# A change to a kernel

A Trainium2 kernel in raw Bass. Each change is traced through the code before it is run; then its result is given, and at the end why.

## The inputs

From the reference program:

~~~python
D_MODEL = 1024
BATCH = 1
SEQ = 1024
DEPTH = 1
DEC_BATCH = 8
DEC_SEQ = 8
PAST_LEN = 1024
PAGE_SIZE = 128
H_M = 4
DH_M = D_MODEL // 2 // H_M
W_M = H_M * DH_M
H_S = 8
DH_S = D_MODEL // 2 // H_S
W_S = H_S * DH_S
N_IN = 4 * W_M + 2 * H_M + 3 * W_S
MLSTM_CHUNK = 64
SB_QBLOCK = 128
SB_BIAS_INIT = -7.0
GATE_SOFTCAP = 15.0
PEER_HEADS = 8
PEER_NKEYS = 128
PEER_NEXPERTS = PEER_NKEYS * PEER_NKEYS
PEER_DKEY = 256
PEER_TOPK = 16
PEER_BLOCK = 128
EPS = 1e-6
kernel_name = 'hymba_mlstm_stickbreak_peer_step'
~~~

The reference program's inputs, by name, type and shape:

~~~text
x_prompt: float32 [1, 1024, 1024]
x_sample: float32 [8, 8, 1024]
cache_sb_k: float32 [1, 80, 128, 8, 64]
cache_sb_v: float32 [1, 80, 128, 8, 64]
state_mlstm_C: float32 [1, 8, 4, 128, 128]
state_mlstm_n: float32 [1, 8, 4, 128]
state_mlstm_m: float32 [1, 8, 4]
page_table: int32 [8, 8]
c_prompt: float32 [1, 1024]
c_sample: float32 [8, 1024]
w_ada: float32 [1, 1024, 6144]
b_ada: float32 [1, 6144]
norm_mix_g: float32 [1, 1024]
norm_ffn_g: float32 [1, 1024]
w_in: float32 [1, 1024, 3592]
b_gates: float32 [1, 8]
qnorm_g: float32 [1, 8, 64]
knorm_g: float32 [1, 8, 64]
sb_bias: float32 [1, 8]
mlstm_head_g: float32 [1, 4, 128]
w_out: float32 [1, 1024, 1024]
w_query: float32 [1, 1024, 2048]
sub_keys_a: float32 [1, 128, 128]
sub_keys_b: float32 [1, 128, 128]
expert_u: float32 [1, 16384, 1024]
expert_v: float32 [1, 16384, 1024]
~~~

## The kernel

This version passes the check below. Parts that the changes do not touch are left out, as marked.

~~~python
from contextlib import ExitStack
import numpy as np
import concourse.bass as bass
from concourse import mybir
ALU = mybir.AluOpType
ACT = mybir.ActivationFunctionType
AX = mybir.AxisListType
F32 = mybir.dt.float32
BF16 = mybir.dt.bfloat16
I32 = mybir.dt.int32
U32 = mybir.dt.uint32
ds = bass.ds
P = 128
D = 1024
KD = D // P
SEQ = 1024
NT = SEQ // P
NB = 8
SQ = 8
NS = NB * SQ
PAST = 1024
PAGE = 128
NPG = PAST // PAGE
# ... lines 24 to 26 left out
NIN = 4 * WM + 2 * HM + 3 * WS
TT = SEQ + NS
CAP = 15.0
EPS = 1e-6
HIDE = -1e30
PH, NK, DK, TK = 8, 128, 128, 16
# ... lines 33 to 38 stand in the diff
        self.sem, self.per, self.ahead = sem, per, ahead
    def at(self, k, n=None):
        return k * self.per + ((self.per if n is None else n) + self.ahead * self.per)
    def ago(self, k, n=None):
        return k * self.per + (self.per if n is None else n)
def build(nc, io):
    ctx = ExitStack()
    with ctx:
        scopes = [(ctx, [])]
        def sem(name):
            scope, held = scopes[-1]
            held.append(scope.enter_context(nc.semaphore(name)))
            return held[-1]
        def pool_dma_sem(name):
            return ctx.enter_context(nc.semaphore(name))
        def phase(run, **kw):
            with ExitStack() as scope:
                scopes.append((scope, []))
                run(**kw)
                _, held = scopes.pop()
                with nc.Block() as block:
                    @block.sync
                    def _(sp):
                        for s in held:
                            sp.sem_clear(s)
        def signal(name, per=1, ahead=0):
            return Signal(sem(name), per, ahead)
        passed = {id(e): sem(f"passed_{n}") for n, e in
                  (("pe", nc.tensor), ("act", nc.scalar), ("dve", nc.vector), ("pool", nc.gpsimd), ("sp", nc.sync))}
        def reached(eng, sig, value):
            s = sig.sem if isinstance(sig, Signal) else sig
            eng.wait_ge(s, value)
            if not isinstance(value, int):
                eng.sem_inc(passed[id(eng)], 1)
        def prime(eng, *sigs):
            for s in sigs:
                eng.sem_inc(s.sem, s.ahead * s.per)
        def dram(name, shape, dt=F32):
            return nc.dram_tensor(name, shape, dt, kind="Internal").ap()
        mod_d = dram("mod_d", (1 + NB, 6 * D))
        mix_d = dram("mix_d", ((NT + 1) * P, 4 * WM))
        sq_d = dram("sq_d", ((NT + 1) * P, WS))
        x1_d = dram("x1_d", ((NT + 1) * P, D))
        shared = dict(nc=nc, pool_dma_sem=pool_dma_sem, io=io, sem=sem, signal=signal, reached=reached, prime=prime,
                      mod_d=mod_d, mix_d=mix_d, sq_d=sq_d, x1_d=x1_d)
        outer = ExitStack()
        with outer:
            def sbo(name, shape, dt=F32):
                return outer.enter_context(nc.sbuf_tensor(name, shape, dt))
# ... lines 88 to 92 left out
            with nc.sbuf_tensor("w_in_sb", [P, KD, NIN], F32) as w_in_sb:
# ... lines 94 to 96 left out
            with nc.sbuf_tensor("cols", [P, NT + 1, P], F32) as cols, \
                 nc.sbuf_tensor("bm_rows", [HM, TT], F32) as bm_rows, \
                 nc.sbuf_tensor("carry_all", [P, HM, NT + NB], F32) as carry_all:
                shared.update(cols=cols, bm_rows=bm_rows, carry_all=carry_all)
                phase(gates, **shared)
                phase(prompt_mix, **shared)
# ... lines 103 to 112 stand in the diff
    with ExitStack() as ctx:
        sb = lambda n, s, d=F32: ctx.enter_context(nc.sbuf_tensor(n, s, d))
        ps = lambda n, s, d=F32: ctx.enter_context(nc.psum_tensor(n, s, d))
# ... lines 116 to 127 left out
        b_in = [pool_dma_sem(f"b_ada_in{i}") for i in range(2)]
        ident_done, silu_step, c_turned, c_copied = sem("ident_done"), sem("silu_step"), sem("c_turned"), sem("c_copied")
        mod_summed, mod_added, mod_stored = sem("mod_summed"), sem("mod_added"), [pool_dma_sem(f"mod_stored{i}") for i in range(2)]
# ... lines 131 to 210 left out
def load_rows(eng, dst, mod_d, col, sample):
    if sample:
        src = mod_d[1:1 + NB, col:col + D].unsqueeze(1).broadcast_to([NB, SQ, D])
    else:
        src = mod_d[0:1, col:col + D].broadcast_to([P, D])
    return eng.dma_start(dst, src)
def projection(nc, io, sem, signal, reached, prime, mod_d, mix_d, sq_d, ident, w_in_sb, w_in_loaded, gate_rows, **_):
    with ExitStack() as ctx:
        sb = lambda n, s, d=F32: ctx.enter_context(nc.sbuf_tensor(n, s, d))
        ps = lambda n, s, d=F32: ctx.enter_context(nc.psum_tensor(n, s, d))
# ... lines 221 to 231 left out
        gt = sb("gt", [P, 4, 2 * HM])
# ... lines 233 to 256 left out
        def _(sp):
# ... lines 258 to 272 left out
            def store(k, sample):
                rows = NS if sample else P
                flat = lambda a: a.rearrange("a b t h d -> (a b t) (h d)")
                out_at, here = (ds(0, rows) if sample else ds(k * P, rows)), ds(k * P, rows)
                dst = [sq_d[here, :], flat(io["k_sample" if sample else "k_prompt"])[out_at, :],
                       flat(io["v_sample" if sample else "v_prompt"])[out_at, :]]
                dst += [mix_d[here, j * WM:(j + 1) * WM] for j in range(4)]
                for n, (sig, rise) in enumerate([(staged_dve, 1), (staged_dve, 2), (read_act, 1), (read_act, 2),
                                                 (read_act, 3), (read_act, 4), (staged_dve, 3)]):
                    reached(sp, sig, sig.at(k, rise))
                    sp.dma_start(dst[n], stage[0:rows, n, :]).then_inc(stored.sem, 16)
# ... lines 284 to 292 left out
        def _(pe):
            prime(pe, proj)
            pe.wait_ge(w_in_loaded, 16)
            def turn(k):
                reached(pe, h_done, h_done.at(k))
                for j in range(KD):
                    t = pe.transpose(ps_t[:, j, :], h[:, j * P:(j + 1) * P], ident[:, :])
                t.then_inc(h_turned.sem, 1)
# ... lines 301 to 433 left out
    NCH = NT + NB
    with ExitStack() as ctx:
        sb = lambda n, s, d=F32: ctx.enter_context(nc.sbuf_tensor(n, s, d))
        ps = lambda n, s, d=F32: ctx.enter_context(nc.psum_tensor(n, s, d))
# ... lines 438 to 446 left out
        stepped, exped, turned, m_out = sem("g_stepped"), sem("g_exped"), sem("g_turned"), sem("m_out")
# ... lines 448 to 530 left out
        sb = lambda n, s, d=F32: ctx.enter_context(nc.sbuf_tensor(n, s, d))
        ps = lambda n, s, d=F32: ctx.enter_context(nc.psum_tensor(n, s, d))
# ... lines 533 to 537 left out
        after = sb("after", [P, P])
# ... lines 539 to 551 left out
        junk = sb("junk", [P, P])
# ... lines 553 to 573 left out
        xr_in = signal("xr_in", 16)
# ... lines 575 to 577 left out
        y_out, x1_done, x1_stored = signal("y_out"), signal("x1_done", 1, 1), signal("x1_stored", 16, 1)
# ... lines 579 to 607 left out
            def store(k):
                reached(sp, x1_done, x1_done.at(k))
                sp.dma_start(x1_d[ds(k * P, P), :], xr[:, :]).then_inc(x1_stored.sem, 16)
# ... lines 611 to 709 left out
            def turn(k, w, h):
                if h > 0:
                    reached(pe, at_act, at_act.at(k, h))
                    reached(pe, at_dve, at_dve.at(k, h))
                reached(pe, a_done, a_done.at(k, h + 1))
                for j in range(w // P):
                    t = pe.transpose(psA[:, j * P:(j + 1) * P], A[:, h % 2, j * P:(j + 1) * P], ident[:, :])
                t.then_inc(at_out.sem, 1)
            def weigh(k, w, h, first):
                reached(pe, at_act, at_act.at(k, h + 1))
                reached(pe, at_dve, at_dve.at(k, h + 1))
                if h == 0 and not first:
                    reached(pe, hs_done, hs_done.at(k - 1))
                for j in range(w // P):
                    m = pe.matmul(psO[:, h * DS:(h + 1) * DS], AT[:, h % 2, j, :], V[:, j, h * DS:(h + 1) * DS], start=j == 0, stop=j == w // P - 1)
                m.then_inc(av_out.sem, 1)
# ... lines 726 to 934 left out
        sb = lambda n, s, d=F32: ctx.enter_context(nc.sbuf_tensor(n, s, d))
        ps = lambda n, s, d=F32: ctx.enter_context(nc.psum_tensor(n, s, d))
# ... lines 937 to 950 left out
        den, ssq, fac, junk = sb("s_den", [NS, 2, HM]), sb("s_ssq", [NS, HM]), sb("s_fac", [NS, HM]), sb("s_junk", [NS, P])
        psQ, psN, psE = ps("s_psQ", [P, 2 * HM, NS]), ps("s_psN", [P, NBH]), ps("s_psE", [P, 512])
# ... lines 953 to 977 left out
            def keep(a, pattern, base, cm, fill):
                pool.affine_select(out=a, in_=a, compare_op=ALU.is_ge, fill=fill, base=base, pattern=pattern, channel_multiplier=cm)
                pool.drain()
# ... lines 981 to 1123 left out
def sample_attention(nc, io, sem, pool_dma_sem, signal, reached, prime, mod_d, sq_d, x1_d, ident, hcat_s, **_):
    G, TK_ = NB // 2, PAST + SQ
    with ExitStack() as ctx:
        sb = lambda n, s, d=F32: ctx.enter_context(nc.sbuf_tensor(n, s, d))
        ps = lambda n, s, d=F32: ctx.enter_context(nc.psum_tensor(n, s, d))
# ... lines 1129 to 1137 left out
        pick = sb("a_pick", [P, 4, 2, 16])
# ... lines 1139 to 1146 left out
        rows, rows_g = sb("a_rows", [P, NB * NPG], I32), sb("a_rows_g", [P, 2, 2 * NPG], I32)
# ... lines 1148 to 1153 left out
        psZ, psT = ps("a_psZ", [P, 3 * 512]), [ps(f"a_psT{i}", [P, 512]) for i in range(2)]
# ... lines 1155 to 1157 left out
        k_in, v_in = (Signal(pool_dma_sem(n), 16 * 2 * NPG) for n in ("a_k_in", "a_v_in"))
# ... lines 1159 to 1165 left out
        fin_t, fin_c, y_out, x1_done, x1_kept = sem("a_fin_t"), sem("a_fin_c"), sem("a_y"), sem("a_x1"), sem("a_x1_kept")
# ... lines 1167 to 1192 left out
        def _(pool):
# ... lines 1194 to 1196 left out
            def gather(which):
                pages, dst, sig = ((pages_k, Kp, k_in), (pages_v, Vp, v_in))[which]
# ... lines 1199 to 1205 left out
            def keep(a, pattern, base, cm, op=ALU.is_ge, fill=0.0):
                pool.affine_select(out=a, in_=a, compare_op=op, fill=fill, base=base, pattern=pattern, channel_multiplier=cm)
                pool.drain()
# ... lines 1209 to 1319 left out
        def _(dve):
# ... lines 1321 to 1346 left out
            def pair(g, more=True):
# ... lines 1348 to 1356 left out
                for n in range(1, 16, 2):
                    reached(dve, k_t, k_t.at(g, n + 1))
                    dve.tensor_copy(KT[:, :, n // NPG, (n % NPG) * P:(n % NPG + 1) * P],
                                    psT[1][:, :].rearrange("p (c t) -> p c t", c=4)).then_inc(k_cv.sem, 1)
# ... lines 1361 to 1369 left out
                back = cum[:, ::-1]
# ... lines 1371 to 1386 left out
            pair(G - 1, more=False)
            dve.wait_ge(y_out, 1)
# ... lines 1389 to 1404 stand in the diff
        xp, hf, hot = sb("r_x", [P, D]), sb("hf", [P, D]), sb("r_hot", [P, D])
        qT = sb("qT", [P, 2, 4, P])
        sc = sb("scores", [P, 2, 2 * PH, NK])
# ... lines 1408 to 1412 left out
        found = sb("found", [P, 2, PH * TK])
        gates_e, gsum = sb("gates_e", [P, PH, TK]), sb("gsum", [P, PH])
# ... lines 1415 to 1418 left out
        psT, psQ, psS, psG = ps("r_psT", [P, D]), ps("r_psQ", [P, 512]), ps("r_psS", [P, 512]), ps("psG", [P, 2, GT, NK])
        mods_in, sub_in, set_up, sub_t, sub_c = sem("r_mods_in"), sem("sub_in"), sem("r_setup"), sem("sub_t"), sem("sub_c")
        x_in, x_free = signal("r_x_in", 16), signal("r_x_free")
        wq_in = [sem(f"wq_in{i}") for i in range(2)]
# ... lines 1423 to 1432 stand in the diff
            load_rows(sp, shift[:, :], mod_d, 3 * D, False).then_inc(mods_in, 16)
            def load(k):
                if k >= 1:
                    reached(sp, x_free, x_free.at(k - 1))
                if k == LAST:
                    load_rows(sp, gain[0:NS, :], mod_d, 4 * D, True).then_inc(mods_in, 16)
                    load_rows(sp, shift[0:NS, :], mod_d, 3 * D, True).then_inc(mods_in, 16)
                    sp.wait_ge(mods_in, 16 * 4)
                sp.dma_start(xp[0:rows(k), :], x1_d[k * P:k * P + rows(k), :]).then_inc(x_in.sem, 16)
            def load_query(k, g):
                if k * NG + g >= 2:
# ... lines 1444 to 1450 stand in the diff
            for n, name in enumerate(("sub_keys_a", "sub_keys_b")):
                sp.dma_start(cand2[:, n * NK:(n + 1) * NK], io[name][0]).then_inc(sub_in, 16)
# ... lines 1453 to 1455 left out
            for j in range(LAST + 2):
# ... lines 1457 to 1470 stand in the diff
        def _(pool):
            pool.iota(number_i[:, :], [[1, NK]], base=0, channel_multiplier=0)
            pool.memset(ident[:, :], 0.0)
            pool.drain()
            pool.affine_select(out=ident[:, :], in_=ident[:, :], compare_op=ALU.not_equal, fill=1.0, base=0,
# ... lines 1476 to 1483 stand in the diff
                    pool.tensor_tensor(oa[:, i % 2, :, :], oa[:, i % 2, :, :], kT[:, k % 2, 2, at].unsqueeze(2).broadcast_to([P, GT, NK]),
                                       ALU.mult).then_inc(oa_set, 1)
        @block.tensor
        def _(pe):
# ... lines 1488 to 1490 left out
            pe.transpose(psT[:, NK:2 * NK], cand2[:, NK:2 * NK], ident[:, :]).then_inc(sub_t, 1)
            pe.wait_ge(sub_c, 1)
            def queries(k, g):
                pe.wait_ge(wq_in[g % 2], 16 * (k * 2 + g // 2 + 1))
                if k * NG + g >= 1:
# ... lines 1496 to 1502 stand in the diff
                reached(pe, q_copied, q_copied.at(k, g + 1))
# ... lines 1504 to 1507 left out
                m.then_inc(sc_out.sem, 1)
# ... lines 1509 to 1516 stand in the diff
                if s == 2:
                    reached(pe, hT_a, hT_a.at(k))
                    reached(pe, hT_v, hT_v.at(k))
# ... lines 1520 to 1523 left out
            def spread(k, n):
# ... lines 1525 to 1529 left out
                for t in range(GT):
                    m = pe.matmul(psG[:, i % 2, t, :], ob[:, i % 2, t, :], oa[:, i % 2, t, :], start=True, stop=True)
# ... lines 1532 to 1549 stand in the diff
            act.preload_act_table_set(EXP_LN)
            def copy_queries(k, g):
                reached(act, q_out, q_out.at(k, g + 1))
                if k * NG + g >= 2:
                    act.wait_ge(sc_out.sem, k * NG + g - 1)
                act.activation(qT[:, g % 2, :, :], psQ[:, :].rearrange("p (j t) -> p j t", t=P), ACT.Copy).then_inc(q_copied.sem, 1)
            def copy_scores(k, g):
# ... lines 1557 to 1559 left out
                act.activation(sc[:, k % 2, 4 * g:4 * g + 4, :], psS[:, :].rearrange("p (j t) -> p j t", t=P), ACT.Copy).then_inc(sc_copied.sem, 1)
            def ask(k, s):
                if s == 0:
                    reached(act, ssq_d, ssq_d.at(k))
                    act.activation(rstd[:, :], ssq[:, :], ACT.Ln, scale=1.0 / D, bias=EPS)
                    act.drain()
# ... lines 1566 to 1572 stand in the diff
                    copy_scores(k, s - 3)
            def keep(k, n):
                i = nth(k, n)
                q, t0 = i * GT // HT, i * GT % HT
                act.wait_ge(g_out, i + 1)
                if t0 == 0 and q >= NS_:
                    act.wait_ge(g_stored[q % NS_], 16 * (q // NS_))
                act.activation(gs[:, q % NS_, :, t0:t0 + GT].rearrange("p a t -> p t a"), psG[:, i % 2, :, :], ACT.Copy).then_inc(g_kept, 1)
# ... lines 1581 to 1587 stand in the diff
                    act.activation(oa[:, i % 2, t, :], number[:, :], ACT.Abs, scale=-1.0, bias=kT[:, k % 2, 0, n * GT + t:n * GT + t + 1])
                act.drain()
# ... lines 1590 to 1596 stand in the diff
                        hot_a(j - 1, 2 * s)
                        if s > 0:
                            keep(j - 1, 2 * s - 1)
                    if j + 1 <= LAST and s > 0:
                        ask(j + 1, s)
# ... lines 1602 to 1608 stand in the diff
                    act.activation(gates_e[:, :, :], gates_e[:, :, :], ACT.Exp).then_inc(soft_a.sem, 1)
        @block.vector
        def _(dve):
            dve.wait_ge(sub_t, 1)
            dve.tensor_copy(sub[:, :, :], psT[:, 0:2 * NK].rearrange("p (a n) -> p a n", a=2)).then_inc(sub_c, 1)
# ... lines 1614 to 1657 left out
            def norm_sum(k):
                if k == 0:
                    dve.wait_ge(mods_in, 32)
# ... lines 1661 to 1666 stand in the diff
                reached(dve, rstd_d, rstd_d.at(k))
# ... lines 1668 to 1670 left out
                dve.tensor_tensor(hf[:, :], hf[:, :], shift[:, :], ALU.add).then_inc(h_d.sem, 1)
                dve.drain()
# ... lines 1673 to 1681 stand in the diff
                i, at = nth(k, n), slice(n * GT, (n + 1) * GT)
                if i >= 2:
                    dve.wait_ge(g_out, i - 1)
                dve.tensor_tensor(ob[:, i % 2, :, :], number[:, :].unsqueeze(1).broadcast_to([P, GT, NK]),
                                  kT[:, k % 2, 1, at].unsqueeze(2).broadcast_to([P, GT, NK]), ALU.is_equal).then_inc(ob_set, 1)
            def choose_end(k):
# ... lines 1688 to 1690 left out
                dve.tensor_tensor(gates_e[:, :, :], ts[:, :, :], ts[:, :, 0:1].broadcast_to([P, PH, TK]), ALU.subtract).then_inc(soft_v.sem, 1)
# ... lines 1692 to 1694 left out
                dve.reciprocal(gsum[:, :], gsum[:, :])
# ... lines 1696 to 1701 stand in the diff
                    if s == 0 and j + 1 <= LAST:
# ... lines 1703 to 1711 stand in the diff
                    if 0 <= j <= LAST:
# ... lines 1713 to 1778 stand in the diff
            pool.drain()
            pool.affine_select(out=ident[:, :], in_=ident[:, :], compare_op=ALU.not_equal, fill=1.0, base=0,
# ... lines 1781 to 1790 stand in the diff
            def turn(a, half):
                if half == 0:
                    pe.wait_ge(u_in[a % NU], 16 * (a // NU + 1))
                if a >= 1:
                    pe.wait_ge(u_kept, 2 * (a - 1) + half + 1)
                for j in range(4):
                    c = half * 4 + j
                    t = pe.transpose(psU[:, half, j * P:(j + 1) * P], u[:, a % NU, c * P:(c + 1) * P], ident[:, :])
                t.then_inc(u_turned, 1)
            def products(a, n):
                i = a * NCH + n
                if n == 0:
                    pe.wait_ge(u_kept, 2 * a + 2)
                if i >= 2:
                    pe.wait_ge(h_act, i - 1)
                for j in range(KD):
                    m = pe.matmul(psH[i % 2][:, 0:CW], uT[:, a % 2, j, :], XT[:, j, cols(n)], start=j == 0, stop=j == KD - 1)
# ... lines 1808 to 1848 stand in the diff
            def keep(a, half):
                act.wait_ge(u_turned, 2 * a + half + 1)
# ... lines 1851 to 1906 stand in the diff
        "expert_u", "expert_v"]
_OUTS = [("y_prompt", (1, SEQ, D)), ("y_sample", (NB, SQ, D)),
# ... lines 1909 to 1912 left out
def kernel(**inputs):
# ... lines 1914 to 1916 left out
    arrays, io = {}, {}
    for name in _INS:
        a = np.ascontiguousarray(inputs[name])
        arrays[f"in_{name}"] = a
        io[name] = nc.dram_tensor(f"in_{name}", a.shape, mybir.dt.from_np(a.dtype), kind="ExternalInput").ap()
    for name, shape in _OUTS:
        io[name] = nc.dram_tensor(f"out_{name}", shape, F32, kind="ExternalOutput").ap()
# ... lines 1924 to 1926 left out
~~~

## The check

Each version is built for the chip and then run in the instruction-level simulator with its race detector on. The run must end, and the outputs must be finite and agree with the reference within bounds. A version can fail by a data race, a semaphore race, a deadlock, NaN or inf, wrong values, a read of memory that it has not written, or a refusal by the build. The simulator fills memory that was never written with NaN and refuses most reads of bytes that still belong to an earlier tile.

## Change 1, to the kernel above

~~~diff
--- before.py
+++ after.py
@@ -33,6 +33,8 @@
 NE = NK * NK
 KX = PH * TK
 HT = 32
+NGA = 4
+TD = TT - NGA * P
 EXP_LN = "natural_log_exp_and_others"
 class Signal:
     def __init__(self, sem, per=1, ahead=0):
@@ -103,10 +105,14 @@
                 with nc.sbuf_tensor("hcat_s", [P, D], F32) as hcat_s:
                     phase(sample_mlstm, hcat_s=hcat_s, **shared)
                     phase(sample_attention, hcat_s=hcat_s, **shared)
-        G_d = dram("G_d", ((NT * P + NS) // HT, P, NK, HT))
-        with nc.sbuf_tensor("XT", [P, KD, TT], F32) as XT:
-            phase(routing, XT=XT, G_d=G_d, **shared)
-            phase(dense, XT=XT, G_d=G_d, **shared)
+        G_d = dram("G_d", (TD // HT, P, NK, HT))
+        hf_d = dram("hf_d", (NGA * P, D))
+        with nc.sbuf_tensor("XT", [P, KD, TD], F32) as XT, \
+             nc.sbuf_tensor("ids", [P, NGA, KX], I32) as ids, \
+             nc.sbuf_tensor("pick_gates", [P, NGA, KX], F32) as pick_gates:
+            shared.update(XT=XT, G_d=G_d, hf_d=hf_d, ids=ids, pick_gates=pick_gates)
+            phase(routing, **shared)
+            phase(apply, **shared)
 def modulation(nc, io, sem, pool_dma_sem, signal, reached, prime, mod_d, ident, w_in_sb, w_in_loaded, **_):
     NC_, CH = 6 * D // 512, 512
     NBUF = 3
@@ -1389,16 +1395,18 @@
             dve.tensor_tensor(gate_a[:, :], psO[0:NS, :, :].rearrange("p a n -> p (a n)"), gate_a[:, :], ALU.mult)
             dve.drain()
             dve.tensor_tensor(xr[:, :], gate_a[:, :], xr[:, :], ALU.add).then_inc(x1_done, 1)
-def routing(nc, io, sem, signal, reached, prime, mod_d, x1_d, XT, G_d, **_):
+def routing(nc, io, sem, signal, reached, prime, mod_d, x1_d, XT, G_d, hf_d, ids, pick_gates, **_):
     NG, GT, NS_ = 4, 8, 3
     LOW = -3e38
     LAST = NT
     rows = lambda k: P if k < NT else NS
-    groups = lambda k: rows(k) // GT
+    groups = lambda k: rows(k) // GT if k >= NGA else 0
     with ExitStack() as ctx:
         sb = lambda n, s, d=F32: ctx.enter_context(nc.sbuf_tensor(n, s, d))
         ps = lambda n, s, d=F32: ctx.enter_context(nc.psum_tensor(n, s, d))
         ident = sb("r_ident", [P, P])
+        hT_g = sb("hT_g", [P, KD, P])
+        ids_f = sb("ids_f", [P, KX])
         w_q = sb("w_query_sb", [P, 2, KD, 512])
         sub = sb("sub_keys_T", [P, 2, NK])
         gain, shift = sb("r_gain", [P, D]), sb("r_shift", [P, D])
@@ -1423,10 +1431,12 @@
         ssq_d, rstd_d, h_d, h_t, hT_a, hT_v = (signal(f"r_{n}") for n in ("ssq_d", "rstd_d", "h_d", "h_t", "hT_a", "hT_v"))
         q_out, q_copied, sc_out, sc_copied = signal("q_out", NG), signal("q_copied", NG), signal("sc_out", NG), signal("sc_copied", NG)
         soft_v, soft_a, made, made_t, kT_set = signal("soft_v"), signal("soft_a"), signal("made"), signal("made_t"), signal("kT_set")
+        hf_kept = signal("hf_kept", 16)
         oa_hot, oa_set, ob_set, g_out, g_kept = sem("oa_hot"), sem("oa_set"), sem("ob_set"), sem("g_out"), sem("g_kept")
         g_stored = [sem(f"g_stored{i}") for i in range(NS_)]
         block = ctx.enter_context(nc.Block())
-        nth = lambda k, n: k * (P // GT) + n
+        nth = lambda k, n: (k - NGA) * (P // GT) + n
+        turned = lambda k, js: hT_g[:, js, :] if k < NGA else XT[:, js, (k - NGA) * P:(k - NGA) * P + rows(k)]
         @block.sync
         def _(sp):
             load_rows(sp, gain[:, :], mod_d, 4 * D, False).then_inc(mods_in, 16)
@@ -1444,7 +1454,7 @@
                     sp.wait_ge(q_out.sem, k * NG + g - 1)
                 sp.dma_start(w_q[:, g % 2, :, :], io["w_query"][0, :, g * 512:(g + 1) * 512].rearrange("(k p) n -> p k n", p=P)).then_inc(wq_in[g % 2], 16)
             def keep(k, quarter):
-                q = k * (P // HT) + quarter
+                q = (k - NGA) * (P // HT) + quarter
                 sp.wait_ge(g_kept, nth(k, (quarter + 1) * HT // GT))
                 sp.dma_start(G_d[q], gs[:, q % NS_, :, :]).then_inc(g_stored[q % NS_], 16)
             load(0)
@@ -1457,14 +1467,17 @@
                 if j + 1 <= LAST:
                     load_query(j + 1, 0)
                     load_query(j + 1, 1)
+                if j < NGA:
+                    sp.wait_ge(h_d.sem, h_d.at(j))
+                    sp.dma_start(hf_d[j * P:(j + 1) * P, :], hf[:, :]).then_inc(hf_kept.sem, 16)
                 if j + 2 <= LAST:
                     load(j + 2)
                 for quarter in range(P // HT):
-                    if j >= 1 and quarter * HT < rows(j - 1):
+                    if j - 1 >= NGA and quarter * HT < rows(j - 1):
                         keep(j - 1, quarter)
                     if j + 1 <= LAST and quarter in (0, 1):
                         load_query(j + 1, 2 + quarter)
-            total = (LAST * P + NS) // HT
+            total = ((LAST - NGA) * P + NS) // HT
             for i in range(NS_):
                 sp.wait_ge(g_stored[i], 16 * len(range(i, total, NS_)))
         @block.gpsimd
@@ -1476,8 +1489,8 @@
                                pattern=[[-1, P]], channel_multiplier=1)
             pool.drain()
             pool.sem_inc(set_up, 1)
-            for k in range(LAST + 1):
-                reached(pool, kT_set, kT_set.at(k))
+            for k in range(NGA, LAST + 1):
+                reached(pool, kT_set, kT_set.at(k - NGA))
                 for n in range(groups(k)):
                     i, at = nth(k, n), slice(n * GT, (n + 1) * GT)
                     pool.wait_ge(oa_hot, i + 1)
@@ -1496,7 +1509,7 @@
                     pe.wait_ge(q_copied.sem, k * NG + g)
                 for c in range(4):
                     for j in range(KD):
-                        m = pe.matmul(psQ[:, c * P:c * P + rows(k)], w_q[:, g % 2, j, c * P:(c + 1) * P], XT[:, j, k * P:k * P + rows(k)],
+                        m = pe.matmul(psQ[:, c * P:c * P + rows(k)], w_q[:, g % 2, j, c * P:(c + 1) * P], turned(k, j),
                                       start=j == 0, stop=j == KD - 1)
                 m.then_inc(q_out.sem, 1)
             def score(k, g):
@@ -1509,8 +1522,8 @@
             def ask(k, s):
                 if s == 1:
                     reached(pe, h_d, h_d.at(k))
-                    if k >= 2:
-                        reached(pe, kT_set, kT_set.at(k - 2))
+                    if k - 2 >= NGA:
+                        reached(pe, kT_set, kT_set.at(k - 2 - NGA))
                     for j in range(KD):
                         t = pe.transpose(psT[:, j * P:(j + 1) * P], hf[:, j * P:(j + 1) * P], ident[:, :])
                     t.then_inc(h_t.sem, 1)
@@ -1532,18 +1545,18 @@
                 m.then_inc(g_out, 1)
             for j in range(-1, LAST + 2):
                 for s in range(PH):
-                    if s == 0 and j >= 1:
+                    if s == 0 and j - 1 >= NGA:
                         reached(pe, made, made.at(j - 1))
                         reached(pe, hT_a, hT_a.at(min(j, LAST)))
                         reached(pe, hT_v, hT_v.at(min(j, LAST)))
                         pe.transpose(psT[:, 0:P], found[:, 0, :], ident[:, :])
                         pe.transpose(psT[:, P:2 * P], found[:, 1, :], ident[:, :])
                         pe.transpose(psT[:, 2 * P:3 * P], gates_e[:, :, :].rearrange("p h k -> p (h k)"), ident[:, :]).then_inc(made_t.sem, 1)
-                    if j >= 1 and 2 * s < groups(j - 1):
+                    if j - 1 >= NGA and 2 * s < groups(j - 1):
                         spread(j - 1, 2 * s)
                     if j + 1 <= LAST:
                         ask(j + 1, s)
-                    if j >= 1 and 2 * s < groups(j - 1):
+                    if j - 1 >= NGA and 2 * s < groups(j - 1):
                         spread(j - 1, 2 * s + 1)
         @block.scalar
         def _(act):
@@ -1566,7 +1579,9 @@
                     act.activation(rstd[:, :], rstd[:, :], ACT.Exp, scale=-0.5).then_inc(rstd_d.sem, 1)
                 if s == 1:
                     reached(act, h_t, h_t.at(k))
-                    act.activation(XT[:, 0:4, k * P:k * P + rows(k)], psT[:, 0:512].rearrange("p (j t) -> p j t", t=P)[:, :, 0:rows(k)], ACT.Copy).then_inc(hT_a.sem, 1)
+                    if 1 <= k < NGA:
+                        act.wait_ge(q_out.sem, q_out.at(k - 1))
+                    act.activation(turned(k, slice(0, 4)), psT[:, 0:512].rearrange("p (j t) -> p j t", t=P)[:, :, 0:rows(k)], ACT.Copy).then_inc(hT_a.sem, 1)
                 if 2 <= s < 2 + NG:
                     copy_queries(k, s - 2)
                 if 3 <= s < 3 + NG:
@@ -1581,7 +1596,7 @@
             def hot_a(k, n):
                 i = nth(k, n)
                 if n == 0:
-                    reached(act, kT_set, kT_set.at(k))
+                    reached(act, kT_set, kT_set.at(k - NGA))
                 if i >= 2:
                     act.wait_ge(g_out, i - 1)
                 for t in range(GT):
@@ -1590,7 +1605,7 @@
                 act.activation(oa[:, i % 2, :, :], oa[:, i % 2, :, :], ACT.Relu, scale=-1.0, bias=1.0).then_inc(oa_hot, 1)
             for j in range(-1, LAST + 2):
                 for s in range(PH):
-                    spreading = j >= 1 and 2 * s < groups(j - 1)
+                    spreading = j - 1 >= NGA and 2 * s < groups(j - 1)
                     if j + 1 <= LAST and s == 0:
                         ask(j + 1, s)
                     if spreading:
@@ -1602,7 +1617,7 @@
                     if spreading:
                         hot_a(j - 1, 2 * s + 1)
                         keep(j - 1, 2 * s)
-                if j >= 1:
+                if j - 1 >= NGA:
                     keep(j - 1, groups(j - 1) - 1)
                 if 0 <= j <= LAST:
                     reached(act, soft_v, soft_v.at(j))
@@ -1661,6 +1676,8 @@
                 reached(dve, x_in, x_in.at(k))
                 if k >= 1:
                     reached(dve, h_t, h_t.at(k - 1))
+                if 1 <= k <= NGA:
+                    reached(dve, hf_kept, hf_kept.at(k - 1))
                 dve.tensor_tensor_reduce(hf[:, :], xp[:, :], xp[:, :], 1.0, 0.0, ALU.mult, ALU.add, ssq[:, :]).then_inc(ssq_d.sem, 1)
                 dve.drain()
             def norm_scale(k):
@@ -1673,9 +1690,11 @@
                 dve.sem_inc(x_free.sem, 1)
             def keep_turned(k):
                 reached(dve, h_t, h_t.at(k))
-                dve.tensor_copy(XT[:, 4:8, k * P:k * P + rows(k)], psT[:, 512:1024].rearrange("p (j t) -> p j t", t=P)[:, :, 0:rows(k)]).then_inc(hT_v.sem, 1)
+                if 1 <= k < NGA:
+                    dve.wait_ge(q_out.sem, q_out.at(k - 1))
+                dve.tensor_copy(turned(k, slice(4, 8)), psT[:, 512:1024].rearrange("p (j t) -> p j t", t=P)[:, :, 0:rows(k)]).then_inc(hT_v.sem, 1)
             def keep_picks(k):
-                reached(dve, made_t, made_t.at(k))
+                reached(dve, made_t, made_t.at(k - NGA))
                 dve.tensor_copy(kT[:, k % 2, :, :], psT[:, 0:3 * P].rearrange("p (j t) -> p j t", t=P)).then_inc(kT_set.sem, 1)
                 dve.drain()
             def hot_b(k, n):
@@ -1696,6 +1715,12 @@
                 dve.drain()
                 dve.tensor_tensor(gates_e[:, :, :], gates_e[:, :, :], gsum[:, :].unsqueeze(2).broadcast_to([P, PH, TK]), ALU.mult)
                 dve.drain()
+                if k < NGA:
+                    dve.scalar_tensor_tensor(out=ids_f[:, :], in0=found[:, 0, :], scalar=float(NK), in1=found[:, 1, :], op0=ALU.mult, op1=ALU.add)
+                    dve.tensor_copy(pick_gates[:, k, :], gates_e[:, :, :].rearrange("p h k -> p (h k)"))
+                    dve.drain()
+                    dve.tensor_copy(ids[:, k, :], ids_f[:, :])
+                    dve.drain()
                 dve.sem_inc(made.sem, 1)
             for j in range(-1, LAST + 2):
                 for s in range(PH):
@@ -1703,9 +1728,9 @@
                         norm_sum(j + 1)
                     if 0 <= j <= LAST:
                         side(j, 2 * s)
-                    if s == 0 and j >= 1:
+                    if s == 0 and j - 1 >= NGA:
                         keep_picks(j - 1)
-                    if j >= 1 and 2 * s < groups(j - 1):
+                    if j - 1 >= NGA and 2 * s < groups(j - 1):
                         hot_b(j - 1, 2 * s)
                     if s == 0 and j + 1 <= LAST:
                         norm_scale(j + 1)
@@ -1713,66 +1738,89 @@
                         side(j, 2 * s + 1)
                     if s == 1 and j + 1 <= LAST:
                         keep_turned(j + 1)
-                    if j >= 1 and 2 * s < groups(j - 1):
+                    if j - 1 >= NGA and 2 * s < groups(j - 1):
                         hot_b(j - 1, 2 * s + 1)
                     if 0 <= j <= LAST:
                         pairs(s)
                 if 0 <= j <= LAST:
                     choose_end(j)
-def dense(nc, io, sem, pool_dma_sem, signal, reached, mod_d, x1_d, XT, G_d, **_):
-    NBK, NU, NGB, CW = 8, 3, 3, TT // 4
-    NCH = TT // CW
+def apply(nc, io, sem, pool_dma_sem, mod_d, x1_d, XT, G_d, hf_d, ids, pick_gates, **_):
+    NBK, NU, NW, NY, GA = 8, 3, 9, 4, 4
+    NCH = 2
+    CW = TD // NCH
     NBLK = NK // NBK
     UNITS = NCH * KD
+    NGU, NGV, PB, LAG = 5, 4, 8, 12
+    PICKS = NGA * KX
     with ExitStack() as ctx:
         sb = lambda n, s, d=F32: ctx.enter_context(nc.sbuf_tensor(n, s, d))
         ps = lambda n, s, d=F32: ctx.enter_context(nc.psum_tensor(n, s, d))
         ident = sb("e_ident", [P, P])
-        YT = sb("YT", [P, KD, TT])
+        YT = sb("YT", [P, KD, TD])
         u = sb("e_u", [P, NU, D])
         uT = sb("e_uT", [P, 2, KD, P])
         v = sb("e_v", [P, NBK, D])
-        g = sb("e_g", [P, NGB, TT])
-        W = sb("e_W", [P, NBK, TT])
-        gate, gate_s = sb("e_gate", [P, D]), sb("e_gate_s", [NS, D])
-        x1 = sb("e_x1", [P, 2, D])
-        psU, psH, psY, psF = ps("psU", [P, 2, 512]), [ps(f"psH{i}", [P, 512]) for i in range(2)], [ps(f"psY{i}", [P, 512]) for i in range(2)], ps("psF", [P, D])
+        g = sb("e_g", [P, 2, TD // HT, GA, HT])
+        W = sb("e_W", [P, NW, TD])
+        gate = sb("e_gate", [P, D])
+        x1 = sb("e_x1", [P, D])
+        gu, gv = sb("pick_u", [P, NGU, D]), sb("pick_v", [P, NGV, D])
+        xg, acc = sb("x_rows", [P, D]), sb("acc", [P, D])
+        junk = sb("e_junk", [P, D], BF16)
+        dot, wgt = sb("pick_dot", [P, 2, PB]), sb("pick_w", [P, 2, PB])
+        psU, psH, psY = ps("psU", [P, 2, 512]), [ps(f"psH{i}", [P, 512]) for i in range(2)], [ps(f"psY{i}", [P, 512]) for i in range(NY)]
         set_up = sem("e_setup")
-        u_in, g_in = [sem(f"e_u_in{i}") for i in range(NU)], [sem(f"e_g_in{i}") for i in range(NGB)]
-        v_in = [pool_dma_sem(f"e_v_in{i}") for i in range(NBK)]
+        u_in, g_in, v_in = [sem(f"e_u_in{i}") for i in range(NU)], [sem(f"e_g_in{i}") for i in range(2)], [sem(f"e_v_in{i}") for i in range(NBK)]
         u_turned, u_kept, h_out, h_act, weighed, y_out, y_added = (sem(f"e_{n}") for n in ("u_turned", "u_kept", "h_out", "h_act", "weighed", "y_out", "y_added"))
-        gates_in, x1_in = sem("e_gates_in"), [sem(f"e_x1_in{i}") for i in range(2)]
+        gate_in, gate_s_in, x1_in = sem("e_gate_in"), sem("e_gate_s_in"), [sem(f"e_x1_in{i}") for i in range(2)]
         f_out, f_read, f_done, f_kept = sem("f_out"), sem("f_read"), sem("f_done"), [sem(f"f_kept{i}") for i in range(2)]
+        pu_in, pv_in = [pool_dma_sem(f"pick_u_in{i}") for i in range(NGU)], [pool_dma_sem(f"pick_v_in{i}") for i in range(NGV)]
+        xg_in, xr_in, y_kept = pool_dma_sem("x_rows_in"), pool_dma_sem("x1_rows_in"), pool_dma_sem("y_rows_kept")
+        dotted, acted, spent, y_set = sem("dotted"), sem("acted"), sem("spent"), sem("y_set")
         block = ctx.enter_context(nc.Block())
         u_rows = io["expert_u"][0].rearrange("(a b) d -> a b d", b=P)
         v_rows = io["expert_v"][0].rearrange("(a b) d -> a b d", b=P)
         cols = lambda n: slice(n * CW, (n + 1) * CW)
-        rows = lambda k: P if k < NT else NS
+        ND = NT + 1 - NGA
+        rows = lambda k: P if k < ND - 1 else NS
         chunk_of = lambda k: (k * P + rows(k) - 1) // CW
+        fin_x, fin_y, fin_g = lambda k: gu[:, k % 2, :], lambda k: gv[:, k % 2, :], gu[0:NS, 2, :]
+        picks_by = lambda a: min(2 * (a + 1) + UNITS * (max(a - 1, 0) // NBK), PICKS)
         def store(sp, k):
             sp.wait_ge(f_done, k + 1)
-            dst = io["y_sample"].rearrange("b q d -> (b q) d") if k == NT else io["y_prompt"][0, k * P:(k + 1) * P, :]
-            sp.dma_start(dst, x1[0:rows(k), k % 2, :]).then_inc(f_kept[k % 2], 16)
+            dst = io["y_sample"].rearrange("b q d -> (b q) d") if k == ND - 1 else io["y_prompt"][0, (NGA + k) * P:(NGA + k + 1) * P, :]
+            sp.dma_start(dst, fin_x(k)[0:rows(k), :]).then_inc(f_kept[k % 2], 16)
         @block.sync
         def _(sp):
+            load_rows(sp, gate[:, :], mod_d, 5 * D, False).then_inc(gate_in, 16)
+            def load_v(b, t):
+                if b >= 1 and t == 0:
+                    sp.wait_ge(y_out, UNITS * b)
+                sp.dma_start(v[:, t, :], v_rows[b * NBK + t]).then_inc(v_in[t], 16)
             for a in range(NK):
+                b, t = divmod(a, NBK)
                 if a >= NU:
                     sp.wait_ge(u_turned, 2 * (a - NU + 1))
                 sp.dma_start(u[:, a % NU, :], u_rows[a]).then_inc(u_in[a % NU], 16)
-                if a >= NGB:
-                    sp.wait_ge(weighed, NCH * (a - NGB + 1))
-                sp.dma_start(g[:, a % NGB, :].rearrange("p (q t) -> p q t", t=HT), G_d[:, :, a, :].rearrange("q b t -> b q t")).then_inc(g_in[a % NGB], 16)
-            load_rows(sp, gate[:, :], mod_d, 5 * D, False).then_inc(gates_in, 16)
-            load_rows(sp, gate_s[:, :], mod_d, 5 * D, True).then_inc(gates_in, 16)
-            for k in range(NT + 1):
+                if a % GA == 0:
+                    i = a // GA
+                    if i >= 2:
+                        sp.wait_ge(weighed, NCH * GA * (i - 1))
+                    sp.dma_start(g[:, i % 2, :, :, :], G_d[:, :, a:a + GA, :].rearrange("q b a t -> b q a t")).then_inc(g_in[i % 2], 16)
+                if 4 <= t < NBK:
+                    load_v(b, 2 * (t - 4))
+                    load_v(b, 2 * (t - 4) + 1)
+            sp.wait_ge(spent, PICKS)
+            load_rows(sp, fin_g, mod_d, 5 * D, True).then_inc(gate_s_in, 16)
+            for k in range(ND):
                 if k >= 2:
                     sp.wait_ge(f_kept[k % 2], 16 * (k // 2))
-                sp.dma_start(x1[0:rows(k), k % 2, :], x1_d[k * P:k * P + rows(k), :]).then_inc(x1_in[k % 2], 16)
+                sp.dma_start(fin_x(k)[0:rows(k), :], x1_d[(NGA + k) * P:(NGA + k) * P + rows(k), :]).then_inc(x1_in[k % 2], 16)
                 if k >= 1:
                     store(sp, k - 1)
-            store(sp, NT)
-            sp.wait_ge(f_kept[0], 16 * (NT // 2 + 1))
-            sp.wait_ge(f_kept[1], 16 * (NT // 2))
+            store(sp, ND - 1)
+            for i in range(2):
+                sp.wait_ge(f_kept[i], 16 * len(range(i, ND, 2)))
         @block.gpsimd
         def _(pool):
             pool.memset(ident[:, :], 0.0)
@@ -1781,10 +1829,37 @@
                                pattern=[[-1, P]], channel_multiplier=1)
             pool.drain()
             pool.sem_inc(set_up, 1)
-            for a in range(NK):
-                if a >= NBK and a % NBK == 0:
-                    pool.wait_ge(y_out, UNITS * (a // NBK))
-                pool.dma_start(v[:, a % NBK, :], v_rows[a]).then_inc(v_in[a % NBK], 16)
+            def fetch_u(i):
+                k, j = divmod(i, KX)
+                if j == 0:
+                    if k >= 1:
+                        pool.wait_ge(dotted, i)
+                    pool.dma_start(xg[:, :], hf_d[k * P:(k + 1) * P, :]).then_inc(xg_in, 16)
+                if i >= NGU:
+                    pool.wait_ge(dotted, i - NGU + 1)
+                pool.indirect_dma_start(gu[:, i % NGU, :], None, io["expert_u"][0], bass.IndirectOffsetOnAxis(ids[:, k, j:j + 1], 0)).then_inc(pu_in[i % NGU], 16)
+            def fetch_v(i):
+                k, j = divmod(i, KX)
+                if i >= NGV:
+                    pool.wait_ge(spent, i - NGV + 1)
+                pool.indirect_dma_start(gv[:, i % NGV, :], None, io["expert_v"][0], bass.IndirectOffsetOnAxis(ids[:, k, j:j + 1], 0)).then_inc(pv_in[i % NGV], 16)
+                if j == PB and k >= 1:
+                    keep(k - 1)
+                if j == 2 * PB:
+                    if k >= 1:
+                        pool.wait_ge(y_kept, 16 * k)
+                    pool.dma_start(x1[:, :], x1_d[k * P:(k + 1) * P, :]).then_inc(xr_in, 16)
+            def keep(k):
+                pool.wait_ge(y_set, k + 1)
+                pool.dma_start(io["y_prompt"][0, k * P:(k + 1) * P, :], x1[:, :]).then_inc(y_kept, 16)
+            V_LAG = LAG - NGV + 1
+            for i in range(PICKS + V_LAG):
+                if i < PICKS:
+                    fetch_u(i)
+                if i >= V_LAG:
+                    fetch_v(i - V_LAG)
+            keep(NGA - 1)
+            pool.wait_ge(y_kept, 16 * NGA)
         @block.tensor
         def _(pe):
             pe.wait_ge(set_up, 1)
@@ -1808,41 +1883,39 @@
                 m.then_inc(h_out, 1)
             def sums(b, n, c):
                 i = b * UNITS + n * KD + c
-                if i >= 2:
-                    pe.wait_ge(y_added, i - 1)
+                if i >= NY:
+                    pe.wait_ge(y_added, i - NY + 1)
                 for t in range(NBK):
                     if c == 0:
                         pe.wait_ge(weighed, NCH * (b * NBK + t) + n + 1)
                     if c == 0 and n == 0:
                         pe.wait_ge(v_in[t], 16 * (b + 1))
-                    m = pe.matmul(psY[i % 2][:, 0:CW], v[:, t, c * P:(c + 1) * P], W[:, t, cols(n)], start=t == 0, stop=t == NBK - 1)
+                    m = pe.matmul(psY[i % NY][:, 0:CW], v[:, t, c * P:(c + 1) * P], W[:, (b * NBK + t) % NW, cols(n)], start=t == 0, stop=t == NBK - 1)
                 m.then_inc(y_out, 1)
             def turn_back(k):
                 pe.wait_ge(y_added, (NBLK - 1) * UNITS + (chunk_of(k) + 1) * KD)
                 if k >= 1:
                     pe.wait_ge(f_read, k)
                 for c in range(KD):
-                    t = pe.transpose(psF[0:rows(k), c * P:(c + 1) * P], YT[:, c, k * P:k * P + rows(k)], ident[:, :])
+                    t = pe.transpose(psU[0:rows(k), c // 4, c % 4 * P:(c % 4 + 1) * P], YT[:, c, k * P:k * P + rows(k)], ident[:, :])
                 t.then_inc(f_out, 1)
             turn(0, 0)
             turn(0, 1)
-            back = 0
-            for b in range(NBLK):
-                for t in range(NBK):
-                    a = b * NBK + t
+            for a in range(NK):
+                b, t = divmod(a, NBK)
+                for n in range(NCH):
+                    products(a, n)
+                    if a + 1 < NK:
+                        turn(a + 1, n)
+                if t == 0 and b >= 1:
                     for n in range(NCH):
-                        products(a, n)
-                        if a + 1 < NK and n < 2:
-                            turn(a + 1, n)
-                for n in range(NCH):
-                    for c in range(KD):
-                        sums(b, n, c)
-                        if b == NBLK - 1 and c in (2, 5) and back <= NT and chunk_of(back) < n:
-                            turn_back(back)
-                            back += 1
-            while back <= NT:
-                turn_back(back)
-                back += 1
+                        for c in range(KD):
+                            sums(b - 1, n, c)
+            for n in range(NCH):
+                for c in range(KD):
+                    sums(NBLK - 1, n, c)
+            for k in range(ND):
+                turn_back(k)
         @block.scalar
         def _(act):
             act.preload_act_table_set("gelu_and_others")
@@ -1851,56 +1924,119 @@
                 if a >= 2 and half == 0:
                     act.wait_ge(h_out, NCH * (a - 1))
                 act.activation(uT[:, a % 2, 4 * half:4 * half + 4, :], psU[:, half, :].rearrange("p (j e) -> p j e", e=P), ACT.Copy).then_inc(u_kept, 1)
+            def pick_gelu(m):
+                act.wait_ge(dotted, (m + 1) * PB)
+                act.activation(dot[:, m % 2, :], dot[:, m % 2, :], ACT.Gelu).then_inc(acted, 1)
+            gelus = 0
             keep(0, 0)
             keep(0, 1)
             for a in range(NK):
+                b, t = divmod(a, NBK)
                 for n in range(NCH):
                     i = a * NCH + n
                     act.wait_ge(h_out, i + 1)
-                    if a >= NBK and a % NBK == 0 and n == 0:
-                        act.wait_ge(y_out, UNITS * (a // NBK))
-                    act.activation(W[:, a % NBK, cols(n)], psH[i % 2][:, 0:CW], ACT.Gelu).then_inc(h_act, 1)
-                    if a + 1 < NK and n < 2:
+                    if a >= NW:
+                        act.wait_ge(y_out, UNITS * ((a - NW) // NBK + 1))
+                    act.activation(W[:, a % NW, cols(n)], psH[i % 2][:, 0:CW], ACT.Gelu).then_inc(h_act, 1)
+                    if a + 1 < NK:
                         keep(a + 1, n)
+                while (gelus + 1) * PB <= picks_by(a):
+                    pick_gelu(gelus)
+                    gelus += 1
+                if t == 0 and b >= 1:
+                    while (gelus + 1) * PB <= picks_by(a) + UNITS:
+                        pick_gelu(gelus)
+                        gelus += 1
+            while gelus < PICKS // PB:
+                pick_gelu(gelus)
+                gelus += 1
         @block.vector
         def _(dve):
+            def weigh(a, n):
+                i = a * NCH + n
+                dve.wait_ge(h_act, i + 1)
+                if a % GA == 0 and n == 0:
+                    dve.wait_ge(g_in[a // GA % 2], 16 * (a // GA // 2 + 1))
+                w = W[:, a % NW, cols(n)].rearrange("p (q t) -> p q t", t=HT)
+                qs = slice(n * CW // HT, (n + 1) * CW // HT)
+                dve.tensor_tensor(w, w, g[:, a // GA % 2, qs, a % GA, :], ALU.mult).then_inc(weighed, 1)
             def add(b, n, c):
                 i = b * UNITS + n * KD + c
                 dve.wait_ge(y_out, i + 1)
                 if b == 0:
-                    dve.tensor_copy(YT[:, c, cols(n)], psY[i % 2][:, 0:CW]).then_inc(y_added, 1)
+                    dve.tensor_copy(YT[:, c, cols(n)], psY[i % NY][:, 0:CW]).then_inc(y_added, 1)
                 else:
-                    dve.tensor_tensor(YT[:, c, cols(n)], YT[:, c, cols(n)], psY[i % 2][:, 0:CW], ALU.add).then_inc(y_added, 1)
+                    dve.tensor_tensor(YT[:, c, cols(n)], YT[:, c, cols(n)], psY[i % NY][:, 0:CW], ALU.add).then_inc(y_added, 1)
+            def dot_pick(i):
+                if i % KX == 0:
+                    dve.wait_ge(xg_in, 16 * (i // KX + 1))
+                dve.wait_ge(pu_in[i % NGU], 16 * (i // NGU + 1))
+                if i <= LAG:
+                    dve.drain()
+                dve.tensor_tensor_reduce(junk[:, :], gu[:, i % NGU, :], xg[:, :], 1.0, 0.0, ALU.mult, ALU.add,
+                                         dot[:, i // PB % 2, i % PB:i % PB + 1]).then_inc(dotted, 1)
+            def spend_pick(i):
+                k, j = divmod(i, KX)
+                m, o = divmod(i, PB)
+                if o == 0:
+                    dve.wait_ge(acted, m + 1)
+                    dve.tensor_tensor(wgt[:, m % 2, :], dot[:, m % 2, :], pick_gates[:, k, j:j + PB], ALU.mult)
+                dve.wait_ge(pv_in[i % NGV], 16 * (i // NGV + 1))
+                dve.drain()
+                if j == 0:
+                    dve.tensor_scalar(acc[:, :], gv[:, i % NGV, :], wgt[:, m % 2, o:o + 1], None, ALU.mult).then_inc(spent, 1)
+                else:
+                    dve.scalar_tensor_tensor(out=acc[:, :], in0=gv[:, i % NGV, :], scalar=wgt[:, m % 2, o:o + 1], in1=acc[:, :],
+                                             op0=ALU.mult, op1=ALU.add).then_inc(spent, 1)
+                if j == KX - 1:
+                    if k == 0:
+                        dve.wait_ge(gate_in, 16)
+                    dve.wait_ge(xr_in, 16 * (k + 1))
+                    dve.drain()
+                    dve.tensor_tensor(acc[:, :], acc[:, :], gate[:, :], ALU.mult)
+                    dve.drain()
+                    dve.tensor_tensor(x1[:, :], acc[:, :], x1[:, :], ALU.add).then_inc(y_set, 1)
+                    dve.drain()
+            def pick(i):
+                if i < PICKS:
+                    dot_pick(i)
+                if LAG <= i < PICKS + LAG:
+                    spend_pick(i - LAG)
             def finish(k):
-                gt = gate_s if k == NT else gate
+                gt = fin_g if k == ND - 1 else gate
                 r = rows(k)
-                if k == 0:
-                    dve.wait_ge(gates_in, 32)
+                if k == ND - 1:
+                    dve.wait_ge(gate_s_in, 16)
                 dve.wait_ge(f_out, k + 1)
                 dve.wait_ge(x1_in[k % 2], 16 * (k // 2 + 1))
-                dve.tensor_tensor(u[0:r, 0, :], psF[0:r, :], gt[0:r, :], ALU.mult).then_inc(f_read, 1)
-                dve.drain()
-                dve.tensor_tensor(x1[0:r, k % 2, :], u[0:r, 0, :], x1[0:r, k % 2, :], ALU.add).then_inc(f_done, 1)
-                dve.drain()
-            back = 0
-            for b in range(NBLK):
-                for t in range(NBK):
-                    a = b * NBK + t
+                dve.tensor_tensor(fin_y(k)[0:r, :], psU[0:r, :, :].rearrange("p a d -> p (a d)"), gt[0:r, :], ALU.mult).then_inc(f_read, 1)
+                dve.drain()
+                dve.tensor_tensor(fin_x(k)[0:r, :], fin_y(k)[0:r, :], fin_x(k)[0:r, :], ALU.add).then_inc(f_done, 1)
+            at = 0
+            for a in range(NK):
+                b, t = divmod(a, NBK)
+                for n in range(NCH):
+                    if at < picks_by(a):
+                        pick(at)
+                        at += 1
+                    weigh(a, n)
+                if t == 0 and b >= 1:
                     for n in range(NCH):
-                        i = a * NCH + n
-                        dve.wait_ge(h_act, i + 1)
-                        if n == 0:
-                            dve.wait_ge(g_in[a % NGB], 16 * (a // NGB + 1))
-                        dve.tensor_tensor(W[:, t, cols(n)], W[:, t, cols(n)], g[:, a % NGB, cols(n)], ALU.mult).then_inc(weighed, 1)
-                for n in range(NCH):
-                    for c in range(KD):
-                        add(b, n, c)
-                        if b == NBLK - 1 and c in (3, 6) and back <= NT and chunk_of(back) < n:
-                            finish(back)
-                            back += 1
-            while back <= NT:
-                finish(back)
-                back += 1
+                        for c in range(KD):
+                            pick(at)
+                            at += 1
+                            add(b - 1, n, c)
+            for n in range(NCH):
+                for c in range(KD):
+                    pick(at)
+                    at += 1
+                    add(NBLK - 1, n, c)
+            while at < PICKS + LAG:
+                pick(at)
+                at += 1
+            dve.drain()
+            for k in range(ND):
+                finish(k)
 _INS = ["x_prompt", "x_sample", "cache_sb_k", "cache_sb_v", "state_mlstm_C", "state_mlstm_n", "state_mlstm_m",
         "page_table", "c_prompt", "c_sample", "w_ada", "b_ada", "norm_mix_g", "norm_ffn_g", "w_in", "b_gates",
         "qnorm_g", "knorm_g", "sb_bias", "mlstm_head_g", "w_out", "w_query", "sub_keys_a", "sub_keys_b",
~~~

### Trace

1. The diff, hunk by hunk.
- Constants: `NGA = 4`, `TD = 1088 - 512 = 576`.
- Driver: `G_d` becomes (18, P, NK, HT); new `hf_d`, `ids`, `pick_gates`; `XT` shrinks to TD columns; `dense` becomes `apply`.
- Routing: `groups` is 0 for k < 4; `hT_g`, `ids_f`, `hf_kept`; `nth`, `turned`, `kT_set` and `made_t` are rebased by NGA; SP stores `hf`; `choose_end` writes `ids` and `pick_gates`.
- Apply: W ring of 9, g in groups of 4 values of `a`, psY of 4 banks, psF dropped, v loaded from SP, gathers on Pool into `gu` and `gv`, Vector dot and spend with `dotted`, `acted`, `spent`, and a finish that reuses `gu`, `gv`, `psU`.

2. Space. Apply per partition: XT 18432, ids and pick_gates 4096, ident 512, YT 18432, u 12288, uT 8192, v 32768, g 18432, W 20736, gate and x1 8192, gu 20480, gv 16384, xg and acc 8192, junk 2048, small 128: 189312 bytes. The old phase took 187648. The Trainium skill's SBUF page gives about 208 KiB usable, so this is not near the limit. PSUM: psU 2, psH 2, psY 4, eight banks exactly. CW = 288 fp32 fits a bank.

3. `hf` store. SP at j waits `h_d.at(j)`, then sends `hf` and raises `hf_kept`. The next writer of `hf` is `norm_sum(k)`, which waits `hf_kept.at(k - 1)` for k = 1..4, values 16..64, covering all four stores. Can it block? SP at j = k-1 first does `load_query(k, 0)` and `(k, 1)`, needing q_out up to 4k, that is all queries of k-1, issued by PE in j = k-2. Those need copies by Scalar up to j = k-2, earlier Vector work, and loads and stores that SP has already issued. No cycle.

4. `hT_g` has one buffer. Scalar and Vector both wait `q_out.at(k - 1)` for k = 1..3 before overwriting it, and the queries that read it come after `hT_a` and `hT_v`. At k = 4 the target is XT column 0; at k = 8 columns 512..575.

5. Removed waits. With the `made` block skipped for j-1 < 4, does PE still know psT was emptied before `ask(k, 1)` writes it? At s == 2 of k-1, PE reached `hT_a.at(k-1)` and `hT_v.at(k-1)`. Yes. `found` and `gates_e` then have Vector as their only late reader, with drains. `kT_set` and `made_t` rise only from k = 4, and every printed wait subtracts NGA. The waits in `copy_scores` are left out.

6. `ids`. `found0 * 128 + found1`: spread puts `ob` (index 1) on the partition and `oa` (index 0) on the free axis of G_d, and `v_rows` is (a b), so row a*128+b agrees. A drain separates `ids_f` from the int copy. `gates_e` and `found` share the (h k) order. Quarters q run 0..17, total 18, matching G_d.

7. Streams in apply. g: group i >= 2 waits `weighed >= 8*(i-1)`, groups 0..i-2, so slot i%2 is free. v: block b waits `y_out >= 16*b` at slot 0, issued first, at t = 4. At a = 12 SP waits for 16 sums; PE issues them at a = 8 and needs u only to 9 and g groups 0..2, all sent. W: a = 9 waits y_out 16 (slot 0, block 0); a = 16 waits 16 (slot 7); a = 17 waits 32 (slot 8 held a = 8). PE issues sums(1) at a = 16, after products(16) and turn(17). The ring closes. psY: unit i waits y_added i-3, correct for four banks.

8. Pool against Vector. `V_LAG = 9`. At trip i, fetch_u(i) needs dot(i-5), behind spend(i-18); v has been fetched to i-10. fetch_v(i-9) needs spend(i-13), which sits in pick(i-1), whose u is fetched. Tile turn: fetch_u(128) waits dotted 128; Vector must pass spend(114), v is fetched to 118. `keep(0)` at v index 136 (trip 145) needs spend(127), at pick 139; u is fetched to 145. x1's reload waits `y_kept`. Final waits: 64. Each gather semaphore has one transfer in flight, since its successor waits `dotted` or `spent`.

9. Scalar against Vector. picks_by(3) = 8, so gelu(0) follows a = 3; spend(0) comes at pick 12, a = 6. At a = 8, picks_by = 18, window picks 18..33; Scalar does gelu(2) at dotted 24 and gelu(3) at 32. Vector needs acted 3 at pick 28, after dotted 24. The adds between need only PE sums, whose inputs precede them. Scalar's a = 9 wait on y_out 16 comes after these gelus. At a = 16 the window is 50..65: group 6 needs dotted 56 and is spent at 60. At a = 127 picks_by = 496, gelu(61) is done; the last sums take 496..511, and group 62 is spent at 508. No cycle. `dot` slot m%2 is rewritten from pick 8m+16, after the wait on `acted` at 8m+12.

10. Same-engine order on Vector. The Trainium skill warns that Vector's implicit flush does not make a read-after-write safe. `spend_pick` drains between the `wgt` product and its use and between successive `acc` updates; `dot_pick` drains for i <= 12, and afterwards each spend's drain separates the `junk` writes. The tile end drains around `acc` and `x1`.

11. The bf16 `junk`: could it trip a precision check? The sum goes to fp32 `dot`; `junk` is only the elementwise output and nobody reads it. The skill states Vector computes in fp32 internally. What the builder thinks of a narrow elementwise output beside an fp32 sum is not printed; a residual risk.

12. Finish. SP waits `spent >= 512` before putting fin_g and x1 rows in `gu`; every gather was consumed by then. Slots 0, 1 alternate, k >= 2 waits `f_kept`, last waits 48 and 32. psU's last Scalar read is covered by PE's `u_kept >= 256` in products(127, 0), and later reuse by `f_read`. chunk_of: 0, 0, 1, 1, 1 for k = 0..4, with y_added 248 or 256. fin_y slots are separated by the next trip's drain.

13. Operands: indirect gathers take a [P, 1] int32 column and a table at offset 0; DMA and Pool touch only SBUF and DRAM. Every apply parameter is in `shared`.

14. No fault is found. The riskiest new access is the reuse of `dot` and `gu` across Pool, Vector and Scalar; `dve.wait_ge(acted, m + 1)` and `pool.wait_ge(dotted, i - NGU + 1)` close it. The remaining doubt is the left-out waits of `copy_scores` and the bf16 `junk`. The forecast is a pass.

Verdict before the run: it passes the check (chance of passing: 80 in 100).

### Result

The version passed the check. It also gave the right result on a Trainium2 chip.

## Why change 1 passed

A near version failed with a data race:

~~~text
RaceCondition: Single-core race (core 0)
WRITE(e_junk) without proper synchronization with prior op WRITE(e_junk) which is DVE instruction #2532, but this WRITE is only synchronized with DVE instructions through #2531.
Prior Instruction I-25690 : DVE TENSOR_TENSOR_REDUCE wait:S[pick_u_in0]>=16 out=[dt.bfloat16@e_junk_set:[[1024, 128], [1, 1024]], dt.float32@pick_dot_set:[[16, 128], [1, 1]]] in=[dt.float32@pick_u_set:[[5120, 128], [1, 1024]], dt.float32@x_rows_set:[[1024, 128], [1, 1024]], 0, 1] isa_opcode=174 verify=True op_name=TENSOR_TENSOR_REDUCE rd1_en=True subdim=0 shape=CustomDveShape.TTSS imm2=0.0 row=1 perf_max=0 stateful=False 
[cut]
~~~

From that version to this one:

~~~diff
--- before.py
+++ after.py
@@ -1841,13 +1841,13 @@
             def fetch_v(i):
                 k, j = divmod(i, KX)
-                if j == 0:
+                if i >= NGV:
+                    pool.wait_ge(spent, i - NGV + 1)
+                pool.indirect_dma_start(gv[:, i % NGV, :], None, io["expert_v"][0], bass.IndirectOffsetOnAxis(ids[:, k, j:j + 1], 0)).then_inc(pv_in[i % NGV], 16)
+                if j == PB and k >= 1:
+                    keep(k - 1)
+                if j == 2 * PB:
                     if k >= 1:
                         pool.wait_ge(y_kept, 16 * k)
                     pool.dma_start(x1[:, :], x1_d[k * P:(k + 1) * P, :]).then_inc(xr_in, 16)
-                if i >= NGV:
-                    pool.wait_ge(spent, i - NGV + 1)
-                pool.indirect_dma_start(gv[:, i % NGV, :], None, io["expert_v"][0], bass.IndirectOffsetOnAxis(ids[:, k, j:j + 1], 0)).then_inc(pv_in[i % NGV], 16)
-                if j == NGV and k >= 1:
-                    keep(k - 1)
             def keep(k):
                 pool.wait_ge(y_set, k + 1)
@@ -1972,4 +1972,6 @@
                     dve.wait_ge(xg_in, 16 * (i // KX + 1))
                 dve.wait_ge(pu_in[i % NGU], 16 * (i // NGU + 1))
+                if i <= LAG:
+                    dve.drain()
                 dve.tensor_tensor_reduce(junk[:, :], gu[:, i % NGU, :], xg[:, :], 1.0, 0.0, ALU.mult, ALU.add,
                                          dot[:, i // PB % 2, i % PB:i % PB + 1]).then_inc(dotted, 1)
~~~

The easiest place to break was the Vector engine's scratch `junk`. Every `dot_pick` writes the same `junk[:, :]`, and for dots 1 to 12 neither its waits on `pu_in` and `xg_in` nor the neighbouring `weigh` orders it after the previous write.

What keeps it right is `if i <= LAG: dve.drain()`. `spend_pick` starts only at pick 12, and `pick(12)` calls `dot_pick(12)` before `spend_pick(0)`, so dots 0 to 12 have no other drain. From 13 on, the drain in the preceding `spend_pick` stands between two dots.

The near version lacked that drain. Its message names both writes as `e_junk`; the prior one, with `wait:S[pick_u_in0]>=16`, is dot 0. The later write, likely dot 1, is synchronized only through #2531, one short of #2532. The deciding rule, that program order on Vector does not order two overlapping writes, comes from the message. The Vector page's measured warning concerns read-after-write.

The same diff shows a second fault, not run because the race came first: at k = 1, j = 0, Pool waited `y_kept` for 16, but `keep(0)` stood later on Pool, at `j == NGV`. Now `keep(k - 1)` comes at `j == PB`, before the wait at `j == 2 * PB`.

The trace in hindsight. Step 10 decided it: it gives "drains for i <= 12" and then each spend's drain, which is the bound the near version's message turns on, though its cited rule covers reads and `junk` is a double write. Step 8 closed the other repaired place: keep(0) at v index 136 precedes the x1 reload at index 144. Recounts agree: 189312 bytes, V_LAG 9, picks_by(127) = 496, y_added 248 and 256, final waits 48 and 32. Step 14 named `dot` and `gu` as riskiest; the near version broke on `junk`. The pass settles step 11's doubt about a bf16 `junk` in the build, and the simulator reported no fault from the waits of `copy_scores`, which steps 5 and 14 left open as not printed.

To carry over. When a pipelined loop on Vector reuses one scratch output, check that a drain, or a wait that covers the earlier write, separates every two writes, including the first trips before the later stage that supplies the drain has begun.
